# A change to a kernel

A Trainium2 kernel in raw Bass. Each change is traced through the code before it is run; then its result is given, and at the end why.

## The inputs

From the reference program:

~~~python
D_MODEL = 1024
BATCH = 1
SEQ = 512
DEPTH = 2
HEAD_DIM = 64
N_Q_HEADS = 12
N_KV_HEADS_A = 4
N_MEM_HEADS = 4
N_MEM = 256
MIX_WIDTH = (N_Q_HEADS + N_MEM_HEADS) * HEAD_DIM
W_IN_A = (N_Q_HEADS + 2 * N_KV_HEADS_A + N_MEM_HEADS) * HEAD_DIM
W_IN_B = (3 * N_Q_HEADS + N_MEM_HEADS) * HEAD_DIM
WINDOW = 128
BLOCK = 128
GRID_W = 64
NA_ROWS_MAX = 8
NA_COLS = 16
D_FF = -(-8 * D_MODEL // (3 * 256)) * 256
N_LAYERS_A = (DEPTH + 1) // 2
N_LAYERS_B = DEPTH // 2
EPS = 1e-6
NEG_INF = -1e30
N_META = 16
D_CONV = 512
CONV_A_WIDTH = 3
DN_HEADS = 4
DN_HEAD_DIM = 128
DN_DIM = DN_HEADS * DN_HEAD_DIM
DN_CONV_WIDTH = 4
DN_CHUNK = 64
D_MIX = D_CONV + DN_DIM
IN_DIM = 3 * D_CONV + 4 * DN_DIM + 2 * DN_HEADS
SWA_HEADS = 16
SWA_KV_HEADS = 4
SWA_HEAD_DIM = 64
SWA_WINDOW = 128
SWA_BLOCK = 128
D_FF_2 = 2816
FFN_CONV_WIDTH = 3
N_EVEN = (DEPTH + 1) // 2
N_ODD = DEPTH // 2
_drawn_inputs = setup_inputs
def setup_inputs(seed=0):
    out = dict(first_inputs(seed))
    for name, value in second_inputs(seed + 1).items():
        if name != "x":
            out[name + "_2"] = value
    return out
def setup_inputs(seed=0):
    import zlib
    import numpy as np
    out = dict(_drawn_inputs(seed))
    spreads = {}
    factors = {'norm_mix': 3.776,
     'norm_mem': 8.0,
     'sink_a': 78.351,
     'dn_norm_w_2': 3.446,
     'swa_q_norm_w_2': 8.0,
     'swa_k_norm_w_2': 8.0,
     'swa_sinks_2': 8.0}
    for name, (base, spread) in spreads.items():
        noise = np.random.default_rng([zlib.crc32(name.encode()), seed]).standard_normal(out[name].shape)
        drawn = base * np.exp(spread * noise) if base else spread * noise
        out[name] = __import__('jax').numpy.asarray(drawn.astype(out[name].dtype))
    for name, factor in factors.items():
        out[name] = (out[name] * factor).astype(out[name].dtype)
    return out
~~~

## The kernel

This version passes the check below. Parts that the changes do not touch are left out, as marked.

~~~python
import math
from contextlib import ExitStack, contextmanager
import concourse.bass as bass
from concourse import mybir
P = 128
D = 1024
DT = D // P
META = 16
SEQ = 512
TOK = META + SEQ
HALF = TOK // 2
MEM = 256
HD = 64
FF_T = 2816 // P
FF_G = 2
FF_J = FF_T // FF_G
UP, DOWN = DT, FF_J
EPS = 1e-6
NEG = -1e30
RING = 2
BANK = 512
# ... lines 22 to 24 left out
RPB_R, RPB_C, GRID = 15, 31, 64
# ... lines 26 to 28 left out
class Stage:
    def __init__(self, kind, slab0, norm0, nh0, pair0, tile0, tn0, ffn0, blk=None, src=None, gain=None, after=None,
                 nf=None, nv=None, nt=None, blocks=None, bias=None, sink=None, qt=None, kt=None, group=None, y=None,
                 layer=None, conv=None, y2=None, what=None, n=None):
        self.kind, self.blk, self.layer = kind, blk, layer
        self.slab0, self.norm0, self.nh0, self.pair0 = slab0, norm0, nh0, pair0
        self.tile0, self.tn0, self.ffn0 = tile0, tn0, ffn0
        self.src, self.gain, self.after = src, gain, after
        self.nf, self.nv = nf, nv
# ... lines 38 to 43 stand in the diff
    kinds = []
    def slabs(n, size):
        kinds.extend([size] * n)
        c["slab"] += n
    def add(kind, **kw):
        out.append(Stage(kind, **{k + "0": v for k, v in c.items()}, **kw))
        return out[-1]
    def norm(src, gain, blk):
        after = "loads" if gain <= 1 else "final" if gain == 6 else "slabs"
# ... lines 53 to 76 left out
    a_blocks = [dict(q=META + P * b, nq=P, keys=[(META + P * max(b - 1, 0), P * (min(b + 1, 3) - max(b - 1, 0) + 1))],
                     chunks=[(P * i, P, max(b - 1, 0) + i) for i in range(min(b + 1, 3) - max(b - 1, 0) + 1)],
                     bias=P if b == 0 else 0) for b in range(4)]
    n_blocks = [dict(q=META + P * b, nq=P, keys=[(META, SEQ)], chunks=[(P * i, P, i) for i in range(4)],
                     bias=(RPB_R // 2 - 1 - 2 * b) * GRID) for b in range(4)]
# ... lines 82 to 84 left out
    for b in range(4):
        first = max(b - 1, 0)
        n = b - first + 1
        s_blocks.append(dict(q=META + P * b, nq=P, keys=[(META + P * first, P * n), (0, META)],
                             chunks=[(P * i, P, first + i) for i in range(n)] + [(P * n, META, 4)],
                             bias=P if b == 0 else 0))
# ... lines 91 to 109 left out
    tail(7, 2, 0, True)
    norm("x", 8, 2)
    proj(10, 2, 2)
    add("tn", what="qk", n=10)
# ... lines 114 to 119 stand in the diff
    pe = ["rows", "kk", "kq", "at"]
    dve = ["kc", "vc", "gb", "row", "dcol", "dlast", "dt", "dtm", "dl", "dlm", "a1", "a", "qk", "at",
           "x1", "x", "xt1", "xt"]
    act = ["erow", "edec", "elast", "edt", "edl"]
# ... lines 124 to 131 left out
def build(nc, d):
# ... lines 133 to 137 left out
    with ctx:
        def sb(name, shape, dt=f32):
            return ctx.enter_context(nc.sbuf_tensor(name, shape, dt))
        def sem(name):
            return ctx.enter_context(nc.semaphore(name))
        x = sb("x", [P, DT, TOK])
        h_hi = sb("h_hi", [P, DT, TOK], f32r)
        h_lo = sb("h_lo", [P, DT, TOK], f32r)
        raw = sb("raw", [P, RING, DOWN * P])
        w_hi = sb("w_hi", [P, RING, DOWN * P], f32r)
        w_lo = sb("w_lo", [P, RING, DOWN * P], f32r)
        cst = sb("cst", [P, d["consts"].shape[1]])
        ident, ones, halves, tri = (cst[:, i * P:(i + 1) * P] for i in range(4))
# ... lines 151 to 159 left out
        o += 2 * FF_T * 3
        a_taps = vec[:, o:o + 12].rearrange("p (j k) -> p j k", k=3)
        dn_taps = vec[:, o + 12:o + 60].rearrange("p (j k) -> p j k", k=4)
        dn_gain, q_gain, k_gain, eps_col = (vec[:, o + 60 + i:o + 61 + i] for i in range(4))
# ... lines 164 to 169 stand in the diff
            at = nc.sbuf_base
            sb(name, [P, words])
            used = [0]
            def place(tag, shape, dt=f32, at_word=None):
                if at_word is not None:
                    used[0] = at_word
                size = math.prod(shape[1:])
# ... lines 177 to 185 left out
        mem_in = big("mem_in", [P, DT, MEM], f32, 0)
# ... lines 187 to 190 left out
        conv_y = big("conv_y", [P, 4, TOK])
# ... lines 192 to 201 left out
        sq = small("sq", [P, 2, TOK], f32, 4096)
        rstd = small("rstd", [P, TOK])
        normed = small("normed", [P, 2, TOK])
# ... lines 205 to 208 left out
        root = small("root", [P, 2, TOK], f32, 4096 + 2 * TOK)
        normed_o = small("normed_o", [P, 2, TOK])
# ... lines 211 to 217 left out
        after_eq, before = (dn_cst[:, i * P:(i + 1) * P] for i in range(2))
# ... lines 219 to 227 left out
        ps = ctx.enter_context(nc.psum_tensor("ps", [P, 8 * BANK], f32))
        def bank(k):
            return ps[:, k * BANK:(k + 1) * BANK]
        def chunks(blk):
            return {0: [(0, 0, MEM)], 1: [(0, META, SEQ)], 2: [(0, 0, HALF), (BANK, HALF, HALF)]}[blk]
        def acc(s, blk):
            v = ps[:, s * 2 * BANK:(s + 1) * 2 * BANK]
            if blk == 2:
                return v.rearrange("p (c n) -> p c n", c=2)[:, :, 0:HALF]
            return v[:, 0:chunks(blk)[0][2]]
        def halves_of(t, blk):
            return t.rearrange("p (c n) -> p c n", c=2) if blk == 2 else t
        def span(blk):
            return slice(chunks(blk)[0][1], chunks(blk)[-1][1] + chunks(blk)[-1][2])
        def quad(k, n):
            return ps[:, k * BANK:k * BANK + DN_H * n].rearrange("p (h n) -> p h n", h=DN_H)
        def tn_segments(st):
            return {"l2": (qkv, [(0, 4, float(P) ** -0.5), (4, 4, 1.0)], 1.0),
                    "qk": (qk, [(0, 8, q_gain), (8, 2, k_gain)], 1.0 / HD),
                    "head": (qkv, [(8, 4, dn_gain)], 1.0 / P)}[st.what]
        loaded = sem("loaded")
        raw_full = [sem(f"raw_full{s}") for s in range(RING)]
# ... lines 250 to 256 stand in the diff
        pt_done, pt_ready, pv_done, inv_ready, rec_ready = (
            sem(n) for n in ("pt_done", "pt_ready", "pv_done", "inv_ready", "rec_ready"))
        y_moved, y_ready, y_hi_ready, y_lo_ready = (sem(n) for n in ("y_moved", "y_ready", "y_hi_ready", "y_lo_ready"))
        alibi_full, rpb_full, rpb_masked = sem("alibi_full"), sem("rpb_full"), sem("rpb_masked")
        silu_ready, prod_ready, act_hi_ready, act_ready = (
            sem(n) for n in ("silu_ready", "prod_ready", "act_hi_ready", "act_ready"))
        padded_zero, gate_ready, tap_done, conv_ready = (
            sem(n) for n in ("padded_zero", "gate_ready", "tap_done", "conv_ready"))
# ... lines 265 to 271 stand in the diff
        n_dn0, n_dn = delta_steps(META), delta_steps(P)
        def peeled(loop, n, body):
            body(0)
            if n > 1:
                with loop(1, n) as i:
                    body(i)
# ... lines 278 to 309 left out
        def counted(value):
            return not isinstance(value, int) or value >= 1
        block = ctx.enter_context(nc.Block())
        @block.sync
        def _(sp):
# ... lines 315 to 328 left out
            def stream(upto):
                nonlocal at
                upto = min(upto, n_slabs)
                while at < upto:
                    size = kinds[at]
                    end = at
                    while end < upto and kinds[end] == size:
                        end += 2
                    src, first, q0 = d["slabs8" if size == UP else "slabs11"], seen[size], at // 2
                    if at == 0:
                        for s in range(RING):
                            load_slabs(0, s, size, src, s)
                        at, seen[size] = at + 2, seen[size] + 2
                        continue
                    with sp.Fori(0, (end - at) // 2) as i:
                        for s in range(RING):
                            load_slabs(i + q0, s, size, src, 2 * i + first + s)
                    seen[size] += end - at
                    at = end
# ... lines 348 to 387 left out
        def _(pool):
# ... lines 389 to 393 left out
            def stream(upto):
                nonlocal at
                upto = min(upto, n_slabs)
                while at < upto:
                    size, end = kinds[at], at
                    while end < upto and kinds[end] == size:
                        end += 2
                    q0 = at // 2
                    with pool.Fori(0, (end - at) // 2) as i:
                        for s in range(RING):
                            split_lo(i + q0, s, size)
                    at = end
            def attend(st):
                nb = len(st.blocks)
                t = slice(0, TOK) if st.bias == "band" else slice(META, TOK)
                def split(hi, lo, src, done):
                    nc.gpsimd.tensor_copy(hi, src).then_inc(hi_staged, 1)
                    pool.wait_ge(hi_staged, done)
                    return nc.gpsimd.tensor_tensor(lo, src, hi.bitcast(f32), ALU.subtract)
# ... lines 413 to 470 left out
                if st.nt > 2:
                    with pool.Fori(2, st.nt) as i:
                        tile(i)
                for b in range(nb - 3, nb):
# ... lines 475 to 481 stand in the diff
                    attend(st)
            stream(n_slabs)
        @block.scalar
        def _(act):
            def split_hi(q, s, size=UP):
                if isinstance(q, int) and 2 * q + s >= n_slabs:
                    return
                act.wait_ge(raw_full[s], 16 * q + 16)
# ... lines 490 to 513 stand in the diff
                    act.wait_ge(normed_ready, DT * st.nh0 + k + 1)
                    nc.scalar.activation(h_hi[:, k, t], normed[:, k % 2, t], ACT.Copy).then_inc(h_hi_ready, 1)
            def attend(st):
                off = 1 if st.sink is None else 0
# ... lines 518 to 553 left out
                def step(p):
# ... lines 555 to 574 left out
            def ffn(st):
                g0 = st.ffn0 * FF_T
                for g in range(FF_G):
                    q0 = (st.slab0 + g * (2 * FF_J + DT)) // 2
                    def body(j, ahead):
                        done = j + g0 + g * FF_J
                        split_hi(j + q0 + 1, 0, ahead)
                        if st.conv:
                            c0 = done - 2 * FF_T
                            act.wait_ge(pe_done, 2 * (j + q0) + 1)
                            act.wait_ge(padded_zero, st.ffn0 + 1)
                            nc.scalar.activation(halves_of(padded[:, 0, 3:3 + TOK], 2), acc(0, 2), ACT.Copy)\
                                .then_inc(acc_free[0], 1)
                            act.wait_ge(conv_ready, c0 + 1)
                            act.wait_ge(prod_ready, done)
                            nc.scalar.activation(silu_g[:, :], conv[:, 0, :], ACT.Silu).then_inc(silu_ready, 1)
                        else:
                            act.wait_ge(pe_done, 2 * (j + q0) + 1)
                            if not isinstance(done, int) or done >= 1:
                                act.wait_ge(prod_ready, done)
                            nc.scalar.activation(silu_g[:, span(st.blk)], acc(0, st.blk), ACT.Silu)\
                                .then_inc(acc_free[0], 1)
                        split_hi(j + q0 + 1, 1, ahead)
                    body(0, UP)
# ... lines 599 to 609 stand in the diff
                with act.Fori(0, 6) as i:
                    for s in range(RING):
                        split_hi(i + (q0 + 7), s)
                    for s in range(RING):
                        act.wait_ge(ev_conv, 2 * i + s + 1)
                        nc.scalar.activation(qkv[:, 2 * i + s, :], conv[:, s, :], ACT.Silu).then_inc(ev_silu, 1)
                with act.Fori(0, 2) as i:
                    for s in range(RING):
                        split_hi(i + (q0 + 13), s)
                    for s in range(RING):
                        act.wait_ge(pe_done, 2 * (i + q0 + 12) + s + 1)
                        nc.scalar.activation(halves_of(zed[:, 2 * i + s, :], 2), acc(s, 2), ACT.Silu)\
                            .then_inc(acc_free[s], 1)
                act.wait_ge(ba_dve, 4)
                nc.scalar.activation(dn_s[:, 1, :, :], ba[:, :, 0:DN_H], ACT.Exp, scale=-1.0).then_inc(ba_act, 1)
                nc.scalar.activation(dn_s[:, 3, :, :], dn_s[:, 2, :, :], ACT.Exp).then_inc(ba_act, 1)
                nc.scalar.activation(ea[:, :], a_log, ACT.Exp).then_inc(ba_act, 1)
                act.wait_ge(ba_act, 2)
                nc.scalar.activation(dn_s[:, 3, :, :], dn_s[:, 3, :, :], ACT.Ln, bias=1.0).then_inc(ba_act, 1)
            def tile_norm(st):
                buf, segs, scale = tn_segments(st)
                done = st.tn0
                for start, n, _ in segs:
                    def body(i):
                        for s in range(RING):
                            nc.scalar.activation(sq[:, s, :], buf[:, 2 * i + s + start, :], ACT.Square)\
                                .then_inc(tn_sq, 1)
                        for s in range(RING):
                            j = 2 * i + s + done
# ... lines 639 to 646 stand in the diff
                        for s in range(RING):
                            act.wait_ge(acc_free[s], st.slab0 // 2)
                    if st.what == "head":
                        act.wait_ge(d_dve, dn_prev(2, 5))
                    peeled(act.Fori, n // 2, body)
                    done += n
            def delta():
                def chunk(c, n):
# ... lines 655 to 658 left out
                    nc.scalar.activation(erow[:, :, 0:n], row[:, :, 0:n], ACT.Exp).then_inc(d_act, 1)
                    nc.scalar.activation(edec[0:n, :], dcol[0:n, :], ACT.Exp).then_inc(d_act, 1)
# ... lines 661 to 665 left out
                    for s in levels:
                        need(1, ("z", s))
                        nc.scalar.activation(z_m[0:n, :, 0:n], quad(4, n)[0:n], ACT.Copy).then_inc(d_act, 1)
                    need(1, "vn")
                    nc.scalar.activation(v_new[0:n, :, :], quad(5, P)[0:n], ACT.Copy).then_inc(d_act, 1)
# ... lines 671 to 676 left out
            for st in stages:
                if st.kind == "norm":
                    norm(st)
                elif st.kind == "memkv":
                    split_ahead(st.slab0 // 2, 4)
# ... lines 682 to 688 stand in the diff
                    ffn(st)
                elif st.kind == "even":
                    even(st)
                elif st.kind == "tn":
# ... lines 693 to 696 left out
        def _(pe):
            def begin(q, s):
                pe.wait_ge(lo_done, 2 * q + s + 1)
                if not isinstance(q, int) or q >= 1:
                    pe.wait_ge(acc_free[s], q)
            def slab(q, s, blk, nb=UP, hi=h_hi, lo=h_lo):
                begin(q, s)
                for k in range(nb):
                    wk = slice(k * P, (k + 1) * P)
# ... lines 706 to 710 left out
                last.then_inc(pe_done, 1)
            def slab_tokens(q, s, toks):
                begin(q, s)
                for j, (t0, n) in enumerate(toks):
                    out = ps[0:n, s * 2 * BANK + j * P:s * 2 * BANK + (j + 1) * P]
                    for k in range(DT):
                        wk = slice(k * P, (k + 1) * P)
                        for w, a in ((w_hi, h_hi), (w_hi, h_lo), (w_lo, h_hi)):
                            last = nc.tensor.matmul(out, a[:, k, t0:t0 + n], w[:, s, wk],
# ... lines 720 to 749 stand in the diff
                    for s in range(RING):
                        slab_tokens(q0, s, toks)
                else:
                    with pe.Fori(0, st.nv // 2) as i:
                        for s in range(RING):
                            slab_tokens(i + q0, s, toks)
            def attend(st):
# ... lines 757 to 799 left out
                def step(p):
# ... lines 801 to 805 left out
                for s in range(RING):
                    pe.wait_ge(acc_free[s], st.slab0 // 2)
# ... lines 808 to 811 left out
                else:
                    over_pairs(pe.Fori, st, step)
                last = last_pair(st)
                values(last.back(1))
# ... lines 816 to 830 stand in the diff
                    for k in range(DT):
                        for w, a in ((w_ba_hi, h_hi), (w_ba_hi, h_lo), (w_ba_lo, h_hi)):
                            last = nc.tensor.matmul(bank(4)[0:n, 8 * c:8 * c + 8], a[:, k, t0:t0 + n], w[:, k, :],
                                                    start=(k == 0 and w is w_ba_hi and a is h_hi),
                                                    stop=(k == DT - 1 and w is w_ba_lo))
                last.then_inc(ba_done, 1)
            def tile_norm(st):
                buf, segs, _ = tn_segments(st)
                done = st.tn0
# ... lines 840 to 851 left out
            def delta():
# ... lines 853 to 901 left out
            for st in stages:
# ... lines 903 to 906 left out
                elif st.kind == "proj":
                    proj(st)
                elif st.kind == "att":
# ... lines 910 to 916 stand in the diff
                elif st.kind == "ffn":
                    ffn(st)
                elif st.kind == "even":
# ... lines 920 to 925 left out
        def _(dve):
# ... lines 927 to 932 left out
            def loop(first, end):
                settle()
                with dve.Fori(first, end) as i:
                    yield i
                    settle()
            def wait(sem_, value):
                settle()
                dve.wait_ge(sem_, value)
            def stt(*a, **kw):
                settle()
                busy[0] = True
                return nc.vector.scalar_tensor_tensor(*a, **kw)
            def tt(*a, **kw):
                settle()
                busy[0] = True
                return nc.vector.tensor_tensor(*a, **kw)
# ... lines 949 to 952 left out
            def copy(*a, **kw):
                settle()
                busy[0] = True
                return nc.vector.tensor_copy(*a, **kw)
            def recip(*a, **kw):
                settle()
                busy[0] = True
                return nc.vector.reciprocal(*a, **kw)
# ... lines 961 to 964 left out
            def fill(*a, **kw):
                settle()
                busy[0] = True
# ... lines 968 to 978 stand in the diff
                    if st.src == "final":
# ... lines 980 to 996 stand in the diff
                    for s in range(RING):
                        ended(q, s)
                        copy(mk[:, layer, s, :], acc(s, 0)).then_inc(acc_free[s], 1)
                    for s in range(RING):
                        ended(q + 1, s)
                        copy(mv[:, layer, :, s * P:(s + 1) * P],
                                              acc(s, 0).rearrange("p (b n) -> p b n", b=2)).then_inc(acc_free[s], 1)
            def proj(st):
                q0 = st.slab0 // 2
                with loop(0, st.nf // 2) as i:
                    for s in range(RING):
                        ended(i + q0, s)
                        copy(halves_of(qk[:, 2 * i + s, span(st.blk)], st.blk), acc(s, st.blk))\
                            .then_inc(acc_free[s], 1)
# ... lines 1011 to 1027 left out
            def attend(st):
                scale = HD ** -0.5
                def bias(p):
                    c = p.c
                    if st.bias in ("alibi", "rpb"):
                        return bias_sb[:, p.tile_slot, :, c["bias"]:c["bias"] + p.n]
# ... lines 1034 to 1056 left out
                def invert(p):
# ... lines 1058 to 1060 left out
                    recip(p_inv[0:p.nq, p.slot, :], p_sum[0:p.nq, p.slot, :]).then_inc(inv_ready, 1)
                def normalise(p):
                    wait(y_moved, p.count + 1)
                    y = y_sb[:, p.slot, 0:p.nq]
                    tt(y, y, bank(6 + p.slot)[:, P:P + p.nq], ALU.mult).then_inc(y_ready, 1)
                def step(p):
# ... lines 1067 to 1069 left out
                    if p.back(2).exists:
                        normalise(p.back(2))
                over_pairs(loop, st, step)
                last = last_pair(st)
# ... lines 1074 to 1089 stand in the diff
                    def body(j):
                        done = j + st.ffn0 * FF_T + g * FF_J
                        if st.conv:
                            c0 = done - 2 * FF_T
                            layer = st.ffn0 - 2
                            wait(acc_free[0], j + q0 + 1)
                            w = [ffn_taps[:, layer, j + g * FF_J, k:k + 1] for k in range(3)]
                            ts(conv[:, 0, :], padded[:, 0, 3:3 + TOK], w[2], None, ALU.mult)\
                                .then_inc(tap_done, 1)
                            wait(tap_done, 2 * c0 + 1)
                            stt(conv[:, 0, :], padded[:, 0, 2:2 + TOK], w[1], conv[:, 0, :],
                                                           ALU.mult, ALU.add).then_inc(tap_done, 1)
                            wait(tap_done, 2 * c0 + 2)
                            stt(conv[:, 0, :], padded[:, 0, 1:1 + TOK], w[0], conv[:, 0, :],
                                                           ALU.mult, ALU.add).then_inc(conv_ready, 1)
                            wait(silu_ready, c0 + 1)
                        else:
                            wait(acc_free[0], j + q0 + 1)
                        ended(j + q0, 1)
                        tt(halves_of(prod[:, t], st.blk), halves_of(silu_g[:, t], st.blk),
                                                acc(1, st.blk), ALU.mult).then_inc(acc_free[1], 1)
                        wait(acc_free[1], j + q0 + 1)
                        copy(act_hi[:, j, t], prod[:, t]).then_inc(prod_ready, 1)
                        wait(prod_ready, done + 1)
                        tt(act_lo[:, j, t], prod[:, t], act_hi[:, j, t].bitcast(f32),
                                                ALU.subtract).then_inc(act_ready, 1)
                    wait(pe_done, 2 * q0)
                    if st.conv:
# ... lines 1118 to 1129 stand in the diff
                    k = n - 1 - j
                    sh = slice(3 - j, 3 - j + TOK)
                    if j == 0:
                        ins = ts(out, src[:, sh], w[k], None, ALU.mult)
                    else:
                        wait(sem_, first + j)
                        ins = stt(out, src[:, sh], w[k], out, ALU.mult, ALU.add)
                    if j < n - 1:
                        ins.then_inc(sem_, 1)
# ... lines 1139 to 1144 stand in the diff
                wait(ba_dve, 1)
                tt(w_ba_lo[:, :, :], w_ba[:, :, :], w_ba_hi[:, :, :].bitcast(f32), ALU.subtract)\
                    .then_inc(ba_dve, 1)
                wait(padded_zero, 2)
                with loop(0, 4) as i:
                    ended(i + q0, 0)
                    copy(halves_of(prod[:, :], 2), acc(0, 2)).then_inc(acc_free[0], 1)
                    wait(acc_free[0], i + q0 + 1)
                    ended(i + q0, 1)
                    tt(halves_of(padded[:, 0, 3:3 + TOK], 2), halves_of(prod[:, :], 2), acc(1, 2),
                                            ALU.mult).then_inc(acc_free[1], 1)
                    wait(acc_free[1], i + q0 + 1)
# ... lines 1157 to 1184 left out
                wait(head_step, 2)
# ... lines 1186 to 1188 left out
                stt(dn_s[:, 3, :, :], dn_s[:, 0, :, :], 0.0, dn_s[:, 3, :, :], ALU.max,
                                               ALU.add).then_inc(head_step, 1)
                ts(dn_s[:, 1, :, :], dn_s[:, 1, :, :], 1.0, None, ALU.add).then_inc(head_step, 1)
                wait(head_step, 4)
                stt(gate[:, :, :], dn_s[:, 3, :, :], -1.0,
                                               ea[:, :].unsqueeze(1).to_broadcast([P, 5, DN_H]), ALU.mult, ALU.mult)\
                    .then_inc(head_step, 1)
                recip(beta[:, :, :], dn_s[:, 1, :, :]).then_inc(head_step, 1)
                wait(head_step, 6)
            def tile_norm(st):
# ... lines 1199 to 1232 stand in the diff
                    t0 = 0 if isinstance(c, int) else P * c + (META - P)
                    def need(which, name):
                        wait((None, d_pe, d_dve, d_act)[which], dn_at(which, c, name))
# ... lines 1236 to 1245 left out
                    copy(kc[:, :, 0:n], qkv[:, 4:8, tok]).then_inc(d_dve, 1)
# ... lines 1247 to 1299 left out
                wait(tn_out, 8)
# ... lines 1301 to 1306 left out
            for st in stages:
                if st.kind == "norm":
                    norm(st)
                elif st.kind == "memkv":
                    memkv(st)
                elif st.kind == "proj":
                    proj(st)
# ... lines 1314 to 1320 stand in the diff
                    even(st)
                elif st.kind == "tn":
                    tile_norm(st)
                elif st.kind == "delta":
# ... lines 1325 to 1371 left out
    for layer in range(2):
# ... lines 1373 to 1419 left out
~~~

## The check

Each version is built for the chip and then run in the instruction-level simulator with its race detector on. The run must end, and the outputs must be finite and agree with the reference within bounds. A version can fail by a data race, a semaphore race, a deadlock, NaN or inf, wrong values, a read of memory that it has not written, or a refusal by the build. The simulator fills memory that was never written with NaN and refuses most reads of bytes that still belong to an earlier tile.

## Change 1, to the kernel above

~~~diff
--- before.py
+++ after.py
@@ -38,6 +38,7 @@
         self.nt, self.blocks, self.bias, self.sink = nt, blocks, bias, sink
         self.qt, self.kt, self.group, self.y = qt, kt, group, y
         self.conv, self.y2, self.what, self.n = conv, y2, what, n
+        self.next_norm = None
 def plan():
     out = []
     c = dict(slab=0, norm=0, nh=0, pair=0, tile=0, tn=0, ffn=0)
@@ -114,6 +115,9 @@
     c["tn"] += 10
     att(nt=8, blocks=s_blocks, bias="band", sink=1, qt=0, kt=8, group=4, y=0, layer=3)
     tail(9, 2, 1, True)
+    for a, b in zip(out, out[1:]):
+        if b.kind == "norm" and b.after == "slabs":
+            a.next_norm = b
     return out, kinds
 def delta_steps(n):
     levels = [s for s in range(1, LEVELS) if (1 << s) < n]
@@ -164,6 +168,7 @@
         rows = sb("rows", [P, 12 + 16 + 8])
         sinks = [rows[:, 0:12], rows[:, 12:28]]
         a_log, dt_bias = rows[:, 28:32], rows[:, 32:36]
+        sq_sum = sb("sq_sum", [P, TOK])
         mk = sb("mk", [P, 2, 2, MEM])
         mv = sb("mv", [P, 2, 2, 2 * P])
         def region(name, words):
@@ -250,7 +255,8 @@
         hi_done, lo_done, pe_done = sem("hi_done"), sem("lo_done"), sem("pe_done")
         acc_free = [sem(f"acc_free{s}") for s in range(RING)]
         x_done = sem("x_done")
-        sq_ready, ssq_done, std_ready, rstd_ready = (sem(n) for n in ("sq_ready", "ssq_done", "std_ready", "rstd_ready"))
+        sq_ready, sq_added, ssq_done, ln_ready, rstd_ready = (
+            sem(n) for n in ("sq_ready", "sq_added", "ssq_done", "ln_ready", "rstd_ready"))
         normed_ready, h_hi_ready, h_ready = (sem(n) for n in ("normed_ready", "h_hi_ready", "h_ready"))
         hi_staged, qk_staged, v_staged, s_done, s_read, max_ready, p_ready = (
             sem(n) for n in ("hi_staged", "qk_staged", "v_staged", "s_done", "s_read", "max_ready", "p_ready"))
@@ -265,7 +271,8 @@
         ev_in, ev_tap, ev_conv, ev_silu = (sem(n) for n in ("ev_in", "ev_tap", "ev_conv", "ev_silu"))
         ba_done, ba_dve, ba_act = sem("ba_done"), sem("ba_dve"), sem("ba_act")
         tn_sq, tn_ms, tn_rt, tn_r, tn_out = (sem(n) for n in ("tn_sq", "tn_ms", "tn_rt", "tn_r", "tn_out"))
-        head_step, y2_ready = sem("head_step"), sem("y2_ready")
+        head_step, head_ready, head_hi, head_lo, gated_hi, gated_lo = (
+            sem(n) for n in ("head_step", "head_ready", "head_hi", "head_lo", "gated_hi", "gated_lo"))
         d_pe, d_dve, d_act = sem("d_pe"), sem("d_dve"), sem("d_act")
         stored = sem("stored")
         N_LOADS = 9
@@ -475,7 +482,36 @@
                     y_lo(st.nt - 2, b)
                 for b in range(nb):
                     y_lo(st.nt - 1, b)
+            def norm_lo(st):
+                stream(st.slab0 + 2)
+                t = span(st.blk)
+                for k in range(DT):
+                    pool.wait_ge(h_hi_ready, DT * st.nh0 + k + 1)
+                    nc.gpsimd.tensor_tensor(h_lo[:, k, t], normed[:, k % 2, t], h_hi[:, k, t].bitcast(f32),
+                                            ALU.subtract).then_inc(h_ready, 1)
+            def gated_split(st):
+                pool.wait_ge(ba_done, 1)
+                for s in range(RING):
+                    pool.wait_ge(acc_free[s], st.slab0 // 2)
+                for m in range(4):
+                    nc.gpsimd.tensor_copy(h_hi[:, m, :], conv_y[:, m, :]).then_inc(gated_hi, 1)
+                    pool.wait_ge(gated_hi, m + 1)
+                    nc.gpsimd.tensor_tensor(h_lo[:, m, :], conv_y[:, m, :], h_hi[:, m, :].bitcast(f32),
+                                            ALU.subtract).then_inc(gated_lo, 1)
+            def head_split():
+                for j in range(4):
+                    pool.wait_ge(head_hi, j + 1)
+                    nc.gpsimd.tensor_tensor(h_lo[:, 4 + j, :], normed_o[:, j % 2, :],
+                                            h_hi[:, 4 + j, :].bitcast(f32), ALU.subtract).then_inc(head_lo, 1)
             for st in stages:
+                if st.kind == "norm" and st.src != "final":
+                    norm_lo(st)
+                if st.kind == "delta":
+                    stream(st.slab0)
+                    gated_split(st)
+                    stream(st.slab0 + 2)
+                if st.kind == "tn" and st.what == "head":
+                    head_split()
                 if st.kind == "proj":
                     stream(st.slab0 + st.nf + st.nv)
                 if st.kind == "att":
@@ -490,24 +526,31 @@
                 if not (isinstance(q, int) and q == 0):
                     act.wait_ge(pe_done, 2 * q + s - 1)
                 nc.scalar.activation(w_hi[:, s, 0:size * P], raw[:, s, 0:size * P], ACT.Copy).then_inc(hi_done, 1)
-            def split_ahead(q0, n):
+            def square(st, k, s):
+                n = DT * st.norm0 + k
+                if counted(n - 1):
+                    act.wait_ge(sq_added, n - 1)
+                src, t = mem_in if st.src == "mem" else x, span(st.blk)
+                nc.scalar.activation(sq[:, s, t], src[:, k, t], ACT.Square).then_inc(sq_ready, 1)
+            def split_ahead(q0, n, size=UP, squares=None):
                 with act.Fori(0, n) as i:
                     for s in range(RING):
-                        split_hi(i + (q0 + 1), s)
+                        split_hi(i + (q0 + 1), s, size)
+                        if squares:
+                            act.wait_ge(acc_free[s], i + (q0 + 1))
+                            square(squares, 2 * i + s, s)
             def norm(st):
-                src = mem_in if st.src == "mem" else x
                 t = span(st.blk)
-                for k in range(DT):
-                    if st.after == "slabs":
-                        act.wait_ge(acc_free[k % 2], (st.slab0 - DT + k) // 2 + 1)
-                    if st.after == "final":
-                        act.wait_ge(x_done, k + 1)
-                    if k >= 2:
-                        act.wait_ge(ssq_done, DT * st.norm0 + k - 1)
-                    nc.scalar.activation(sq[:, k % 2, t], src[:, k, t], ACT.Square).then_inc(sq_ready, 1)
-                act.wait_ge(ssq_done, DT * (st.norm0 + 1))
-                nc.scalar.activation(halves_of(rstd[:, t], st.blk), acc(2, st.blk), ACT.Sqrt, scale=1.0 / D,
-                                     bias=eps_col).then_inc(std_ready, 1)
+                if st.after != "slabs":
+                    for k in range(DT):
+                        if st.after == "final":
+                            act.wait_ge(x_done, k + 1)
+                        square(st, k, k % 2)
+                act.wait_ge(ssq_done, st.norm0 + 1)
+                nc.scalar.activation(halves_of(rstd[:, t], st.blk), acc(2, st.blk), ACT.Ln, scale=1.0 / D,
+                                     bias=eps_col).then_inc(ln_ready, 1)
+                act.wait_ge(ln_ready, st.norm0 + 1)
+                nc.scalar.activation(rstd[:, t], rstd[:, t], ACT.Exp, scale=-0.5).then_inc(rstd_ready, 1)
                 if st.src == "final":
                     return
                 for k in range(DT):
@@ -599,11 +642,13 @@
                     with act.Fori(1, FF_J - 1) as j:
                         body(j, UP)
                     body(FF_J - 1, DOWN)
-                    with act.Fori(0, DT // 2 - 1) as j:
-                        for s in range(RING):
-                            split_hi(j + q0 + FF_J + 1, s, DOWN)
+                    squares = st.next_norm if g == FF_G - 1 else None
+                    split_ahead(q0 + FF_J, DT // 2 - 1, DOWN, squares)
                     for s in range(RING):
                         split_hi(q0 + FF_J + DT // 2, s)
+                        if squares:
+                            act.wait_ge(acc_free[s], q0 + FF_J + DT // 2)
+                            square(squares, DT - RING + s, s)
             def even(st):
                 q0 = st.slab0 // 2
                 split_ahead(q0, 6)
@@ -639,8 +684,16 @@
                             act.wait_ge(tn_ms, j + 1)
                             if not isinstance(j, int) or j >= 2:
                                 act.wait_ge(tn_out, j - 1)
-                            nc.scalar.activation(halves_of(root[:, s, :], 2), acc(2 + s, 2), ACT.Sqrt, scale=scale,
+                            nc.scalar.activation(halves_of(root[:, s, :], 2), acc(2 + s, 2), ACT.Ln, scale=scale,
                                                  bias=eps_col).then_inc(tn_rt, 1)
+                        for s in range(RING):
+                            act.wait_ge(tn_rt, 2 * i + s + done + 1)
+                            nc.scalar.activation(root[:, s, :], root[:, s, :], ACT.Exp, scale=-0.5).then_inc(tn_r, 1)
+                        if st.what == "head":
+                            for s in range(RING):
+                                act.wait_ge(head_ready, 2 * i + s + 1)
+                                nc.scalar.activation(h_hi[:, 4 + 2 * i + s, :], normed_o[:, s, :], ACT.Copy)\
+                                    .then_inc(head_hi, 1)
                     if st.what == "l2":
                         act.wait_ge(ev_silu, 12)
                     if st.what == "qk":
@@ -682,7 +735,7 @@
                 elif st.kind == "proj":
                     split_ahead(st.slab0 // 2, (st.nf + st.nv) // 2)
                 elif st.kind == "out":
-                    split_ahead(st.slab0 // 2, DT // 2)
+                    split_ahead(st.slab0 // 2, DT // 2, squares=st.next_norm)
                 elif st.kind == "att":
                     attend(st)
                 elif st.kind == "ffn":
@@ -720,30 +773,44 @@
                                                     start=(k == 0 and w is w_hi and a is h_hi),
                                                     stop=(k == DT - 1 and w is w_lo))
                 last.then_inc(pe_done, 1)
+            def first_slabs(q, blk, nh0):
+                for s in range(RING):
+                    begin(q, s)
+                for k in range(DT):
+                    pe.wait_ge(h_ready, DT * (nh0 - 1) + k + 1)
+                    wk = slice(k * P, (k + 1) * P)
+                    for s in range(RING):
+                        for w, a in ((w_hi, h_hi), (w_hi, h_lo), (w_lo, h_hi)):
+                            for po, to, n in chunks(blk):
+                                last = nc.tensor.matmul(
+                                    ps[:, s * 2 * BANK + po:s * 2 * BANK + po + n], w[:, s, wk], a[:, k, to:to + n],
+                                    start=(k == 0 and w is w_hi and a is h_hi), stop=(k == DT - 1 and w is w_lo))
+                        if k == DT - 1:
+                            last.then_inc(pe_done, 1)
             def many(q0, n, blk, **kw):
                 with pe.Fori(0, n) as i:
                     for s in range(RING):
                         slab(i + q0, s, blk, **kw)
             def norm(st):
-                for k in range(DT):
-                    pe.wait_ge(sq_ready, DT * st.norm0 + k + 1)
-                    if k == 0 and st.norm0:
-                        pe.wait_ge(std_ready, st.norm0)
-                    for po, to, n in chunks(st.blk):
-                        last = nc.tensor.matmul(ps[:, 4 * BANK + po:4 * BANK + po + n], ones, sq[:, k % 2, to:to + n],
-                                                start=(k == 0), stop=(k == DT - 1))
-                    last.then_inc(ssq_done, 1)
+                pe.wait_ge(sq_added, DT * (st.norm0 + 1))
+                if st.norm0:
+                    pe.wait_ge(ln_ready, st.norm0)
+                for po, to, n in chunks(st.blk):
+                    last = nc.tensor.matmul(ps[:, 4 * BANK + po:4 * BANK + po + n], ones, sq_sum[:, to:to + n],
+                                            start=True, stop=True)
+                last.then_inc(ssq_done, 1)
             def memkv(st):
-                pe.wait_ge(h_ready, DT * st.nh0)
                 for layer in range(2):
                     q = st.slab0 // 2 + 2 * layer
-                    for s in range(RING):
+                    if layer == 0:
+                        first_slabs(q, 0, st.nh0)
+                    for s in range(RING * (layer == 1)):
                         slab(q, s, 0)
                     for s in range(RING):
                         slab_tokens(q + 1, s, [(0, P), (P, P)])
             def proj(st):
-                pe.wait_ge(h_ready, DT * st.nh0)
-                many(st.slab0 // 2, st.nf // 2, st.blk)
+                first_slabs(st.slab0 // 2, st.blk, st.nh0)
+                many(st.slab0 // 2 + 1, st.nf // 2 - 1, st.blk)
                 toks = [(META + P * b, P) for b in range(4)] + [(0, META)] * (st.blk == 2)
                 q0 = (st.slab0 + st.nf) // 2
                 if st.nv == 2:
@@ -816,15 +883,16 @@
                 turn(last)
                 values(last)
             def ffn(st):
-                pe.wait_ge(h_ready, DT * st.nh0)
                 for g in range(FF_G):
                     q0 = (st.slab0 + g * (2 * FF_J + DT)) // 2
-                    many(q0, FF_J, st.blk)
+                    if g == 0:
+                        first_slabs(q0, st.blk, st.nh0)
+                    many(q0 + (g == 0), FF_J - (g == 0), st.blk)
                     pe.wait_ge(act_ready, st.ffn0 * FF_T + (g + 1) * FF_J)
                     many(q0 + FF_J, DT // 2, st.blk, nb=DOWN, hi=act_hi, lo=act_lo)
             def even(st):
-                pe.wait_ge(h_ready, DT * st.nh0)
-                many(st.slab0 // 2, 14, 2)
+                first_slabs(st.slab0 // 2, 2, st.nh0)
+                many(st.slab0 // 2 + 1, 13, 2)
                 pe.wait_ge(ba_dve, 2)
                 for c in range(5):
                     n, t0 = (META, 0) if c == 0 else (P, META + P * (c - 1))
@@ -910,7 +978,8 @@
                     attend(st)
                 elif st.kind == "out":
                     if st.y2:
-                        pe.wait_ge(y2_ready, 1)
+                        pe.wait_ge(gated_lo, 4)
+                        pe.wait_ge(head_lo, 4)
                     else:
                         pe.wait_ge(y_lo_ready, st.pair0)
                     many(st.slab0 // 2, DT // 2, st.blk)
@@ -968,11 +1037,21 @@
                 return nc.vector.memset(*a, **kw)
             def ended(q, s):
                 wait(pe_done, 2 * q + s + 1)
+            def clear_sum(st):
+                if st.norm0:
+                    wait(ssq_done, st.norm0)
+                fill(sq_sum[:, span(st.blk)], 0.0)
+            def add_square(st, k, s):
+                t = span(st.blk)
+                wait(sq_ready, DT * st.norm0 + k + 1)
+                tt(sq_sum[:, t], sq_sum[:, t], sq[:, s, t], ALU.add).then_inc(sq_added, 1)
             def norm(st):
                 src = mem_in if st.src == "mem" else x
                 t = span(st.blk)
-                wait(std_ready, st.norm0 + 1)
-                recip(rstd[:, t], rstd[:, t]).then_inc(rstd_ready, 1)
+                if st.after != "slabs":
+                    clear_sum(st)
+                    for k in range(DT):
+                        add_square(st, k, k % 2)
                 wait(rstd_ready, st.norm0 + 1)
                 for k in range(DT):
                     g = gains[:, st.gain, k:k + 1]
@@ -980,17 +1059,10 @@
                         stt(x[:, k, t], x[:, k, t], g, rstd[:, t], ALU.mult, ALU.mult)\
                             .then_inc(x_done, 1)
                         continue
-                    stt(normed[:, k % 2, t], src[:, k, t], g, rstd[:, t], ALU.mult,
-                                                   ALU.mult).then_inc(normed_ready, 1)
-                    if k:
-                        norm_lo(st, k - 1)
-                if st.src != "final":
-                    norm_lo(st, DT - 1)
-            def norm_lo(st, k):
-                t = span(st.blk)
-                wait(h_hi_ready, DT * st.nh0 + k + 1)
-                tt(h_lo[:, k, t], normed[:, k % 2, t], h_hi[:, k, t].bitcast(f32), ALU.subtract)\
-                    .then_inc(h_ready, 1)
+                    if k >= 2:
+                        wait(h_ready, DT * st.nh0 + k - 1)
+                    stt(normed[:, k % 2, t], src[:, k, t], g, rstd[:, t], ALU.mult, ALU.mult)\
+                        .then_inc(normed_ready, 1)
             def memkv(st):
                 for layer in range(2):
                     q = st.slab0 // 2 + 2 * layer
@@ -1074,16 +1146,21 @@
                 invert(last)
                 normalise(last.back(1))
                 normalise(last)
-            def residual(q0, blk):
+            def residual(q0, blk, squares):
+                if squares:
+                    clear_sum(squares)
                 with loop(0, DT // 2) as i:
                     for s in range(RING):
                         ended(i + q0, s)
                         m = 2 * i + s
                         xm = halves_of(x[:, m, span(blk)], blk)
                         tt(xm, xm, acc(s, blk), ALU.add).then_inc(acc_free[s], 1)
+                        if squares:
+                            add_square(squares, m, s)
             def ffn(st):
                 t = span(st.blk)
                 if st.conv:
+                    wait(h_ready, DT * st.nh0)
                     fill(padded[:, 0, 0:3], 0.0).then_inc(padded_zero, 1)
                 for g in range(FF_G):
                     q0 = (st.slab0 + g * (2 * FF_J + DT)) // 2
@@ -1118,12 +1195,7 @@
                         wait(padded_zero, st.ffn0 + 1)
                     with loop(0, FF_J) as j:
                         body(j)
-                    qd = q0 + FF_J
-                    with loop(0, DT // 2) as i:
-                        for s in range(RING):
-                            ended(i + qd, s)
-                            xm = halves_of(x[:, 2 * i + s, t], st.blk)
-                            tt(xm, xm, acc(s, st.blk), ALU.add).then_inc(acc_free[s], 1)
+                    residual(q0 + FF_J, st.blk, st.next_norm if g == FF_G - 1 else None)
             def taps(out, src, w, sem_, first):
                 n = len(w)
                 for j in range(n):
@@ -1139,6 +1211,7 @@
                 return ins
             def even(st):
                 q0 = st.slab0 // 2
+                wait(h_ready, DT * st.nh0)
                 for s in range(RING):
                     fill(padded[:, s, 0:3], 0.0).then_inc(padded_zero, 1)
                 copy(w_ba_hi[:, :, :], w_ba[:, :, :]).then_inc(ba_dve, 1)
@@ -1199,34 +1272,27 @@
                 buf, segs, _ = tn_segments(st)
                 done = st.tn0
                 for start, n, gain in segs:
-                    with loop(0, n // 2) as i:
+                    def body(i):
                         for s in range(RING):
                             j = 2 * i + s + done
-                            wait(tn_rt, j + 1)
-                            recip(root[:, s, :], root[:, s, :]).then_inc(tn_r, 1)
                             wait(tn_r, j + 1)
                             tile = buf[:, 2 * i + s + start, :]
                             if st.what != "head":
                                 stt(tile, tile, gain, root[:, s, :], ALU.mult, ALU.mult)\
                                     .then_inc(tn_out, 1)
                                 continue
-                            step = 3 * (2 * i + s) + 6
-                            stt(normed_o[:, s, :], tile, gain, root[:, s, :], ALU.mult,
-                                                           ALU.mult).then_inc(head_step, 1)
-                            wait(head_step, step + 1)
+                            if counted(2 * i + s - 1):
+                                wait(head_lo, 2 * i + s - 1)
+                            stt(normed_o[:, s, :], tile, gain, root[:, s, :], ALU.mult, ALU.mult)\
+                                .then_inc(tn_out, 1)
                             tt(normed_o[:, s, :], normed_o[:, s, :], zed[:, 2 * i + s, :],
-                                                    ALU.mult).then_inc(head_step, 1)
-                            wait(head_step, step + 2)
-                            split(2 * i + s + 4, normed_o[:, s, :], step + 2).then_inc(tn_out, 1)
+                               ALU.mult).then_inc(head_ready, 1)
+                    if st.what == "head":
+                        peeled(loop, n // 2, body)
+                    else:
+                        with loop(0, n // 2) as i:
+                            body(i)
                     done += n
-                if st.what == "head":
-                    for m in range(4):
-                        last = split(m, conv_y[:, m, :], 18 + m)
-                    last.then_inc(y2_ready, 1)
-            def split(m, src, step):
-                copy(h_hi[:, m, :], src).then_inc(head_step, 1)
-                wait(head_step, step + 1)
-                return tt(h_lo[:, m, :], src, h_hi[:, m, :].bitcast(f32), ALU.subtract)
             def delta():
                 def chunk(c, n):
                     levels = delta_steps(n)[0]
@@ -1314,7 +1380,7 @@
                 elif st.kind == "att":
                     attend(st)
                 elif st.kind == "out":
-                    residual(st.slab0 // 2, st.blk)
+                    residual(st.slab0 // 2, st.blk, st.next_norm)
                 elif st.kind == "ffn":
                     ffn(st)
                 elif st.kind == "even":
~~~

### Trace

1. Hunks in order.
- `Stage`/`plan`: `next_norm` on the stage just before a norm with `after == "slabs"`.
- Buffers: new `sq_sum` [P, 528] fp32, 2112 bytes per partition.
- Semaphores: `std_ready` becomes `ln_ready`; new `sq_added`, `head_ready`, `head_hi`, `head_lo`, `gated_hi`, `gated_lo`; `y2_ready` goes.
- Pool: `norm_lo`, `gated_split`, `head_split`.
- Act: `square` inside `split_ahead`; Sqrt becomes Ln, then Exp(-0.5·).
- Act tile norm: same on `root`; writes `h_hi[4..7]`.
- PE: `first_slabs` interleaves two slabs; the norm is one ones-matmul on `sq_sum` into banks 4 and 5.
- DVE: `clear_sum`, `add_square`, shared `residual`, head path without `split`.

2. Can `sq` be overwritten early? `square` uses n = DT*norm0+k and waits `sq_added >= n-1`. For norm0=1, k=0 (n=8), it waits 7: adds 0..6 are done, so slot 0 (add 6) is free. k=7 waits 14, so add 13 (k=5, slot 1) is done. For norm0=0, n=0 and n=1 give -1 and 0, which `counted` skips; n=2 waits 1. `tile_norm` also uses `sq`, but Act waits `tn_ms` for every tile there, so PE has read it before the next norm writes it.

3. `acc_free` values for the out stage. DVE `residual(q0)` trip i does `tt(xm, xm, acc(s, blk)).then_inc(acc_free[s], 1)`, reaching q0+i+1. Act waits `acc_free[s] >= i + (q0 + 1)`, the same value, then squares tile 2i+s. At i=3, tiles 6 and 7 match. In the ffn, `split_ahead(q0 + FF_J, 3, DOWN, squares)` covers tiles 0..5; the tail waits q0+FF_J+4 and squares tiles 6 and 7. DVE's base is q0+FF_J, so its last value is q0+FF_J+4. These agree.

4. Does the interleave lock? DVE, after freeing (i,0), waits `sq_ready`. Act first runs `split_hi(i+q0+1, 0)`, which waits `pe_done >= 2(i+q0)+1`: slab (i,0), already finished since DVE used it. It squares, then `split_hi(...,1)` needs slab (i,1), which PE can run without DVE, since that accumulator was freed one trip before. Pool supplies the lower weights in `norm_lo`'s `stream(st.slab0 + 2)`. No cycle.

5. `sq_sum`. `clear_sum` waits `ssq_done >= norm0`, now one increment per norm by PE, so the previous matmul has read it. Fill, add, add is a same-engine chain without its own waits. Every helper (`fill`, `tt`, `wait`) calls `settle()` and sets `busy[0]`. The body of `settle` is left out; its calls stand before each operation and at the loop edges. PE then waits `sq_added >= DT*(norm0+1)`, all eight adds, before reading. The fill, squares and matmul cover the same span.

6. Banks 4 and 5. PE waits `ln_ready >= norm0`: Act's previous PSUM read, which is Ln, not Exp. Each chunk has `start=True, stop=True` in its own bank. Act waits `ssq_done >= norm0+1` before Ln, `ln_ready` before the in-place Exp, and DVE waits `rstd_ready >= norm0+1`. This respects the Trainium skill's warning that queue order alone does not make a read-after-write safe. Numerically exp(-0.5·ln(ms+eps)) is 1/sqrt; eps keeps Ln's argument positive.

7. `normed` and `h_lo`. DVE for k≥2 waits `h_ready >= DT*nh0+k-1`; at k=2 that is the first lower half, and Pool produced it after `h_hi_ready`, so both readers of slot 0 are done. At k=7 the value is 6, k=5's reader. Can Pool overwrite `h_lo` still in use by PE? Its `h_hi_ready` follows `normed_ready`, `rstd_ready` and `ssq_done`, the last on a PE matmul after all earlier slabs; the Trainium skill says matmuls complete in program order. Closed.

8. `first_slabs`. `begin(q,0)` and `begin(q,1)` need `lo_done` 2q+2 and both accumulators at q. Pool streams that pair before `h_lo`, and Act split that pair at the end of the previous stage, so no wait on `h_ready` blocks it. Slab s uses banks 2s and 2s+1; for block 2 the two chunks lie in different banks. At k=0 each bank gets one start, so no group clears another's bits despite the interleave. At k=7 `last` belongs to the current s, so `pe_done` becomes 2q+1, then 2q+2. `many` resumes at q+1 with nf//2-1, 13 or FF_J-1 pairs; the even stage totals 14 as before. Memkv skips only layer 0's first pair.

9. Removed DVE ordering: DVE no longer does the lower half, so it could run ahead into small-region aliases of `normed`. Before `padded` fills, both `ffn` and `even` now have `wait(h_ready, DT * st.nh0)`. Other first writes, such as `prod`, follow `ended`, and slab completion needs all eight `h_ready` values. That closes them.

10. Squares now start while the down slabs run. Formerly Act passed `split_hi(..., 1)`, which waited for all down slabs. Does anything PE then reads, such as `act_hi`, alias `sq` at word 4096? Those placement lines are left out, so nothing printed shows an overlap. Silu and conv scratch is finished, because the down slabs wait `act_ready` for all eleven tiles.

11. `gated_split` writes `h_hi[0..3]` before delta ends. `ba_done >= 1` follows PE's last even-stage read of `h_hi`. `acc_free[s] >= slab0//2` requires all 14 pairs; `conv_y` was produced by DVE ahead of its later qkv increments, as far as the printed part shows. A copy then `gated_hi >= m+1` then the subtract orders the pair on Pool. Operands are SBUF only, legal for GpSimd.

12. Head loop. `peeled` gives i=0 as an integer: no `head_lo` wait. At i=1, s=0 waits 1 and s=1 waits 2, so slots 0 and 1 of `normed_o` are read by Pool, after Act. DVE's in-place multiply follows `settle`. `tn_out` now rises after the first `stt`, which is the last read of `root`; Act's wait `tn_out >= j-1` therefore still protects it. Act body 0 waits `head_ready` 1 and 2, which DVE reaches without Act's body 1. PE's out waits `gated_lo >= 4` and `head_lo >= 4`, through which both `h_hi` writers are ordered.

13. The intermediate "final" norm: Pool skips it and Act returns after `rstd_ready`. The next norm waits `x_done >= k+1` before each square, and DVE has issued all eight x writes before `add_square`. No cycle. Old counts of `ssq_done` or `std_ready` in left-out lines cannot be checked.

14. No printed line yields a failure. The riskiest new accesses are the early `sq` writes, guarded by `act.wait_ge(sq_added, n - 1)` and `acc_free`, and Pool's late `normed` reads, closed by `wait(h_ready, DT * st.nh0 + k - 1)`. What remains is aliasing and space in unseen lines; 2112 bytes is a small growth. The forecast is a pass.

Verdict before the run: it passes the check (chance of passing: 75 in 100).

### Result

The version passed the check.

## Why change 1 passed

A near version failed with a data race:

~~~text
RaceCondition: Single-core race (core 0)
WRITE(normed_o_78) without proper synchronization with prior op READ(normed_o_78) which is Pool instruction #424, but this WRITE is only synchronized with Pool instructions through #413.
Prior Instruction I-1608 :  PL TensorTensor wait:S[head_hi]>=1 out=[dt.float32r@h_lo_set+2112:[[4224, 128], [1, 528]]] in=[dt.float32@normed_o_78_set:[[1056, 128], [1, 528]], dt.float32@h_hi_set+2112:[[4224, 128], [1, 528]]] op=AluOpType.subtract  update:S[head_lo]++1
[cut]
~~~

From that version to this one:

~~~diff
--- before.py
+++ after.py
@@ -1282,5 +1282,6 @@
                                     .then_inc(tn_out, 1)
                                 continue
-                            wait(head_lo, 2 * i + s - 1) if not isinstance(i, int) else None
+                            if counted(2 * i + s - 1):
+                                wait(head_lo, 2 * i + s - 1)
                             stt(normed_o[:, s, :], tile, gain, root[:, s, :], ALU.mult, ALU.mult)\
                                 .then_inc(tn_out, 1)
~~~

The place easiest to break is the reuse of `normed_o` in the head path. It has two slots for four tiles, and its last reader is now Pool in `head_split`. DVE's other wait there, `wait(tn_r, j + 1)`, follows Act's Exp and does not depend on Pool's subtract.

The line that keeps it right is `if counted(2 * i + s - 1): wait(head_lo, 2 * i + s - 1)`. Tiles 0 and 1 give -1 and 0, so no wait is issued. Tiles 2 and 3 give 1 and 2, so DVE waits until Pool has read tile 0 or 1.

The near version waited only `if not isinstance(i, int)`. Its message names Pool's read for tile 0: 2112 is 4 × 528, so the output is `h_lo[:, 4, :]`, and the input is slot 0 of `normed_o`. The unordered write is not named by id; likely it is the `stt` of tile 2. Skipping that wait means that `i` was a plain integer there, likely because `loop(1, 2)` has a single trip; the printed lines do not show it. `counted` tests the value, so either form of `i` gets the wait.

The rule, from the code and the message: a slot is rewritten only after its reader on another engine has signalled.

The trace in hindsight. Step 12 decided it: "At i=1, s=0 waits 1 and s=1 waits 2" is what the `counted` line gives, and Pool's `head_lo` counts are the right ones for slots 0 and 1. It noted that `i` is an integer at i=0 but did not ask whether it is an integer or a loop value at i=1; `counted` covers both. Step 14 named other accesses as riskiest, though step 12 had closed this one.

One detail of step 5 is false: of the three helpers that it names, `wait` calls `settle()` but does not set `busy[0]`, as its printed body shows. The conclusion of the step does not rest on that.

Steps 5, 9, 10, 11 and 13 rested partly on left-out lines: the body of `settle`, the aliases in the small region, the writers of `conv_y`, and the place of the "final" norm. The pass settles these doubts for the simulator's check only; a chip run is not run.

To carry over. When the last reader of a double-buffered tile moves to another engine, check that the writer's wait is issued for every reuse, and that its guard tests the wait's value, not whether the loop index is an integer, since a peeled or short loop may pass either.
